# A change to a kernel

A Trainium2 kernel in Tile for eight cores. Each change is traced through the code before it is run; then its result is given, and at the end why.

## The inputs

From the reference program:

~~~python
D_MODEL = 2048
BATCH = 1
SEQ = 256
DEPTH = 1
DEC_BATCH = 1
DEC_SEQ = 256
PAST_LEN = 128
GRID_W = 64
HEAD_DIM = 128
NA_HEADS = 8
DN_HEADS = 8
NA_WIDTH = NA_HEADS * HEAD_DIM
DN_WIDTH = DN_HEADS * HEAD_DIM
MIX_WIDTH = NA_WIDTH + DN_WIDTH
NA_ROWS_MAX = 8
NA_COLS = 16
CONV_K = 5
CHUNK = 64
D_FF = -(-8 * D_MODEL // (3 * 256)) * 256
RMS_EPS = 1e-6
L2_EPS = 1e-6
OFF_NA = 0
OFF_DN = OFF_NA + 3 * NA_WIDTH
OFF_Z = OFF_DN + 3 * DN_WIDTH
OFF_B = OFF_Z + DN_WIDTH
OFF_A = OFF_B + 2 * DN_HEADS
IN_COLS = OFF_A + 2 * DN_HEADS
kernel_name = "hybrid_na_gdn_encoder"
_drawn_inputs = setup_float32
def setup_float32(seed: int = 0) -> dict:
    key = jax.random.key(0)
    ks = jax.random.split(key, 16)
    f32 = jnp.float32
    nrm = lambda k, shape, fan_in: jax.random.normal(k, shape, f32) * (fan_in ** -0.5)
    gain = lambda k, shape: 1.0 + 0.02 * jax.random.normal(k, shape, f32)
    dt = jnp.exp(jax.random.uniform(ks[7], (DEPTH, 2, DN_HEADS), f32,
                                    math.log(1e-3), math.log(1e-1)))
    return {
        "x_prompt": jax.random.normal(ks[0], (BATCH, SEQ, D_MODEL), f32),
        "x_sample": jax.random.normal(ks[1], (DEC_BATCH, DEC_SEQ, D_MODEL), f32),
        "norm_mix_w": gain(ks[2], (DEPTH, D_MODEL)),
        "w_in": nrm(ks[3], (DEPTH, D_MODEL, IN_COLS), D_MODEL),
        "na_rpb": 0.02 * jax.random.normal(ks[4], (DEPTH, NA_HEADS, 2 * NA_ROWS_MAX - 1, 2 * NA_COLS - 1), f32),
        "dn_conv_w": nrm(ks[5], (DEPTH, CONV_K, 3 * DN_WIDTH), CONV_K),
        "dn_A_log": jnp.log(jax.random.uniform(ks[6], (DEPTH, 2, DN_HEADS), f32, 1.0, 16.0)),
        "dn_dt_bias": dt + jnp.log(-jnp.expm1(-dt)),
        "dn_norm_w": gain(ks[8], (DEPTH, HEAD_DIM)),
        "w_out": nrm(ks[9], (DEPTH, MIX_WIDTH, D_MODEL), MIX_WIDTH),
        "norm_ffn_w": gain(ks[10], (DEPTH, D_MODEL)),
        "w_gate": nrm(ks[11], (DEPTH, D_MODEL, D_FF), D_MODEL),
        "w_up": nrm(ks[12], (DEPTH, D_MODEL, D_FF), D_MODEL),
        "w_down": nrm(ks[13], (DEPTH, D_FF, D_MODEL), D_FF),
        "final_norm_w": gain(ks[14], (D_MODEL,)),
    }
def setup_float32(seed=0):
    import zlib
    import numpy as np
    out = dict(_drawn_inputs(seed))
    spreads = {}
    factors = {'norm_mix_w': 3.866,
     'na_rpb': 45.881,
     'dn_norm_w': 6.195,
     'norm_ffn_w': 11.796,
     'final_norm_w': 7.759}
    for name, (base, spread) in spreads.items():
        noise = np.random.default_rng([zlib.crc32(name.encode()), seed]).standard_normal(out[name].shape)
        drawn = base * np.exp(spread * noise) if base else spread * noise
        out[name] = __import__('jax').numpy.asarray(drawn.astype(out[name].dtype))
    for name, factor in factors.items():
        out[name] = (out[name] * factor).astype(out[name].dtype)
    return out
def setup_inputs():
    return {k: jnp.asarray(v).astype(jnp.bfloat16) for k, v in setup_float32(0).items()}
~~~

## The kernel

This version passes the check below. Parts that the changes do not touch are left out, as marked.

~~~python
import itertools
import numpy as np
import ml_dtypes
import concourse.bass as bass
from concourse import mybir
_A8 = ("core_a", "core_b", "hbm")
BF = mybir.dt.bfloat16
F32 = mybir.dt.float32
ACT = mybir.ActivationFunctionType
ALU = mybir.AluOpType
AX = mybir.AxisListType
P = 128
OFF_DN, OFF_Z, OFF_B = 3072, 6144, 7168
LEVELS = (2, 4, 8, 16, 32, 64)
NEG = -1e30
BIG = 29952.0
def input_shard_spec():
    return {
        "na_rpb": (None, _A8, None, None),
        "dn_A_log": (None, None, _A8),
        "dn_dt_bias": (None, None, _A8),
        "w_out": (None, None, _A8),
        "norm_ffn_w": (None, _A8),
        "w_gate": (None, None, _A8),
        "w_up": (None, None, _A8),
        "w_down": (None, None, _A8),
        "final_norm_w": (_A8,),
    }
# ... lines 29 to 31 left out
    ident = (i == j).astype(np.float32)
    flip = (((j // 64) == (i // 64)) & ((j % 64) + (i % 64) == 63)).astype(np.float32)
    incl = [(j <= i).astype(np.float32), (j >= i).astype(np.float32)]
    one = np.ones((P, P), np.float32)
    def lvl(b):
        same = (j // (2 * b)) == (i // (2 * b))
        low = same & ((j // b) % 2 == 1) & ((i // b) % 2 == 0)
        return -low.astype(np.float32)
# ... lines 40 to 51 left out
class _Root:
    def __init__(self, mem, name, shape, dt, off):
        self.mem, self.name, self.shape, self.dt, self.off, self.tile = mem, name, shape, dt, off, None
    def get(self):
        if self.tile is None:
            self.tile = self.mem.pool.tile(self.shape, self.dt, name=self.name, tag=self.name, bufs=1, offset=self.off)
        return self.tile
class _SB:
    def __init__(self, root, make, view):
        self.root, self.make, self.view = root, make, view
    def __getitem__(self, key):
        return _SB(self.root, lambda r: self.make(r)[key], self.view[key])
    def _call(self, name, a, k):
        return _SB(self.root, lambda r: getattr(self.make(r), name)(*a, **k), getattr(self.view, name)(*a, **k))
    def rearrange(self, *a, **k):
        return self._call("rearrange", a, k)
    def unsqueeze(self, *a, **k):
        return self._call("unsqueeze", a, k)
    def to_broadcast(self, *a, **k):
        return self._call("to_broadcast", a, k)
    def bitcast(self, *a, **k):
        return self._call("bitcast", a, k)
    @property
    def shape(self):
        return self.view.shape
    @property
    def dtype(self):
        return self.view.dtype
    def real(self):
        return self.make(self.root.get())
class Mem:
    def __init__(self, shadow, cap):
        self.shadow, self.pool, self.free_list, self.live = shadow, None, [(0, cap)], {}
# ... lines 85 to 97 left out
    def t(self, name, shape, dt=BF, bufs=1, high=False):
        size = int(np.prod(shape[1:])) * (2 if dt == BF else 4)
        size = -(-size // 32) * 32
        off = self._take(size * bufs, high)
        self.live[name] = (off, size * bufs)
        tiles = []
        for b in range(bufs):
            nm = f"{name}r{b}"
            root = _Root(self, nm, list(shape), dt, off + b * size)
            sh = self.shadow.tile(list(shape), dt, name="s_" + nm, tag="s_" + nm, bufs=1, offset=off + b * size)
            tiles.append(_SB(root, lambda r: r, sh))
        return tiles[0] if bufs == 1 else itertools.cycle(tiles).__next__
    def free(self, *names):
        for n in names:
            off, size = self.live.pop(n)
            self.free_list.append((off, off + size))
        merged = []
        for a, b in sorted(self.free_list):
            if merged and merged[-1][1] == a:
                merged[-1] = (merged[-1][0], b)
            else:
                merged.append((a, b))
        self.free_list = merged
class _PT:
    def __init__(self, shape, dt, tag):
        self.shape, self.dt, self.tag, self.real, self.left, self.held = list(shape), dt, tag, None, 0, False
    def __getitem__(self, key):
        return _PS(self, key)
class _PS:
    def __init__(self, root, key):
        self.root, self.key = root, key
        self.shape = np.broadcast_to(np.int8(0), root.shape)[key].shape
def _free(ap):
    return int(np.prod(ap.shape[1:]))
class Rec:
    LAT = {"PE": 0.19, "DVE": 0.13, "ACT": 0.20, "POOL": 0.10, "DMA": 1.35, "COLL": 0.25}
    SLOTS = {"mm": 3, "dn": 5}
    def __init__(self, tc, nc, ps, mem):
        self.tc, self.nc, self.ps, self.mem = tc, nc, ps, mem
        self.ops, self.w, self.r, self.pw, self.pr = [], {}, {}, {}, {}
        self.bias = 0
    def pages(self, ap):
        base, ap = ap.root.off, ap.view
        es = 4 if ap.dtype == F32 else 2
        dims = [list(d) for d in ap.ap]
        off = ap.offset % dims[0][0] if dims[0][0] else ap.offset
        idx = np.array([off])
        for st, n in dims[1:]:
            if st:
                idx = (idx[:, None] + st * np.arange(n)[None, :]).ravel()
        return np.unique((base + idx * es) // 32)
    def op(self, eng, fn, outs, ins, dur, table=None, after=()):
        i = len(self.ops)
        deps, psum = set(after), set()
        for aps, wr in ((ins, False), (outs, True)):
            for ap in aps:
                if isinstance(ap, _PS):
                    root = ap.root
                    psum.add(root)
                    if wr:
                        deps.update(self.pr.get(root, ()))
                    if root in self.pw:
                        deps.add(self.pw[root])
                else:
                    for p in self.pages(ap):
                        if p in self.w:
                            deps.add(self.w[p])
                        if wr:
                            deps.update(self.r.get(p, ()))
        for ap in ins:
            if isinstance(ap, _PS):
                self.pr.setdefault(ap.root, []).append(i)
            else:
                for p in self.pages(ap):
                    self.r.setdefault(p, []).append(i)
        for ap in outs:
            if isinstance(ap, _PS):
                self.pw[ap.root] = i
                self.pr[ap.root] = []
            else:
                for p in self.pages(ap):
                    self.w[p] = i
                    self.r[p] = []
        for root in psum:
            root.left += 1
        deps.discard(i)
        self.ops.append(dict(eng=eng, fn=fn, deps=deps, psum=psum, dur=dur, table=table, prio=i + self.bias))
        return i
    def run(self):
        ops = self.ops
        users = [[] for _ in ops]
        need = [len(o["deps"]) for o in ops]
        ready = [0.0] * len(ops)
        for i, o in enumerate(ops):
# ... lines 192 to 199 left out
        free = dict(self.SLOTS)
        waiting = {t: [] for t in free}
        for o in ops:
            for r in o["psum"]:
                if r not in waiting[r.tag]:
                    waiting[r.tag].append(r)
        table, start, done = "exp", [None] * len(ops), 0
        while done < len(ops):
            best = None
            for e, q in queue.items():
                cand = None
                for i in q:
                    o = ops[i]
                    if any(not r.held and free[r.tag] < (1 if waiting[r.tag][0] is r else 2) for r in o["psum"]):
                        continue
                    t = max(busy[e], ready[i])
# ... lines 216 to 249 left out
        E = mybir.EngineType
# ... lines 251 to 253 left out
    def real(self, a):
        if isinstance(a, _PS):
            root = a.root
            if root.real is None:
                root.real = self.ps.tile(root.shape, root.dt, tag=root.tag, bufs=self.SLOTS[root.tag], name=root.tag)
            return root.real[a.key]
        return a.real() if isinstance(a, _SB) else a
class Eng:
    TABLE = {ACT.Exp: "exp", ACT.Tanh: "exp", ACT.Ln: "ln", ACT.Silu: "silu"}
    def __init__(self, rec, name, eng):
        self.rec, self.name, self.eng = rec, name, eng
    def cost(self, method, out, ins):
        n = _free(out)
        aps = [out] + ins
        if self.name == "PE":
            return max(0.512e-3 * n, 0.04)
        if self.name == "ACT":
            return 0.07 + n / 1200.0
        fast = all(not isinstance(a, _PS) and a.dtype == BF for a in aps)
        if self.name == "DVE":
            if method == "tensor_reduce":
                n = _free(ins[0])
            rate = 1.0 if not fast else (4.0 if method in ("tensor_scalar", "tensor_copy") else 2.0 if method == "tensor_tensor" else 1.0)
            return 0.066 + n / (960.0 * rate)
        return 0.1 + n * 2.0e-3
    def __getattr__(self, method):
        def call(*args, **kw):
            rec = self.rec
            fn = getattr(self.eng, method)
            outs = [kw["out"]] if "out" in kw else [args[0]]
            if kw.get("accum_out") is not None:
                outs.append(kw["accum_out"])
            rest = list(args if "out" in kw else args[1:]) + [v for k, v in kw.items() if k not in ("out", "accum_out")]
            ins = [a for a in rest if isinstance(a, (_PS, _SB))]
            table = None
            if self.name == "ACT":
                table = next((self.TABLE[a] for a in rest if not isinstance(a, (_PS, _SB)) and a in self.TABLE), None)
            dur = self.cost(method, outs[0], ins)
            if ALU.pow in [a for a in rest if not isinstance(a, (_PS, _SB))]:
                dur = 0.25 + 0.2 * _free(outs[0])
            def issue():
                return fn(*[rec.real(a) for a in args], **{k: rec.real(v) for k, v in kw.items()})
            return rec.op(self.name, issue, outs, ins, dur, table)
        return call
def kernel(tc, ins, outs):
# ... lines 299 to 304 left out
    w_in = ins["w_in"][0]
# ... lines 306 to 309 left out
    mem = Mem(shadow.enter_context(tc.sbuf_pool(name="shadow", bufs=1)), 206 * 1024)
    ps = es.enter_context(tc.psum_pool(name="ps", bufs=1))
    M = mem.t
    rec = Rec(tc, nc, ps, mem)
    V_, S_, G_, T_ = (Eng(rec, n, e) for n, e in (("DVE", nc.vector), ("ACT", nc.scalar), ("POOL", nc.gpsimd), ("PE", nc.tensor)))
    hold = {}
    def dma(out, in_, cost, eng=None, after_h=False):
        eng = eng or nc.sync
        store = not isinstance(out, _SB)
        def issue():
            ins_ = eng.dma_start(out=rec.real(out), in_=rec.real(in_))
            if after_h:
                tc.add_manual_dep(ins_.ins, hold["ins"].ins.name, mybir.DependencyInfo(mybir.DependencyClass.Sync, mybir.DependencyReason.DATA), reason="h exchange first")
        return rec.op("DMA", issue, [] if store else [out], [in_] if isinstance(in_, _SB) else [], cost, after=[hold["op"]] if after_h else ())
    def mm_ps(shape, dt=F32):
        return _PT(shape, dt, "mm")
    def dn_ps(shape, dt=F32):
        return _PT(shape, dt, "dn")
    def tok(t):
        return slice(t * P, (t + 1) * P)
    def bc(col):
        return col.to_broadcast([P, P])
    x = M("x", [P, 4, 2048])
    scr = M("scr", [P, 1024], bufs=4)
    early = M("early", [P, 512])
    ident, ones = early[:, 0:128], early[:, 128:256]
    incl = early[:, 256:512]
# ... lines 337 to 339 left out
    wba = M("wba", [P, 16, 32])
    wb4 = M("wb4", [P, 16, 4])
    dg = M("dg", [P, 15, P])
# ... lines 343 to 346 left out
    hs = M("hs", [P, 4])
# ... lines 348 to 353 left out
    def load_x(T):
        dma(x[:, T], xv[T // 2][T % 2], 1.58)
    def wsrc(off):
        return w_in[:, bass.ds(pid * P + off, P)].rearrange("(k p) c -> p k c", p=P)
    def load_w(name, off):
        dma(wts[name][:], wsrc(off), 2.91)
        return wts[name]
    cw = ins["dn_conv_w"][0].rearrange("j (g c) -> (j g) c", g=3)
    dma(early[:], early_d[:, :], 0.4, nc.scalar)
    dma(rows[0:16], ins["norm_mix_w"][0].rearrange("(k p) -> k p", p=P), 0.02, nc.scalar)
    dma(hs[:, 0:2], ins["dn_A_log"][0].rearrange("d h -> (d h)").partition_broadcast(P), 0.06, nc.scalar)
    dma(hs[:, 2:4], ins["dn_dt_bias"][0].rearrange("d h -> (d h)").partition_broadcast(P), 0.06, nc.scalar)
    load_x(0)
    load_x(1)
    dma(wba[:], w_in[:, OFF_B:OFF_B + 32].rearrange("(k p) c -> p k c", p=P), 0.9)
    load_x(2)
    load_x(3)
    dma(rows2[0:15], cw[:, bass.ds(pid * P, P)], 0.02, nc.gpsimd)
    dma(rows2[15:17], ins["norm_ffn_w"][0].rearrange("(k p) -> k p", p=P), 0.02, nc.gpsimd)
    dma(rows2[17:18], ins["dn_norm_w"][:, :], 0.02, nc.gpsimd)
    wk = load_w("wk", OFF_DN + 1024)
    wq = load_w("wq", OFF_DN)
    dma(late[:], late_d[:, :], 1.6)
    wv = load_w("wv", OFF_DN + 2048)
    dma(wtm[:, :, 128:256], wsrc(OFF_Z), 2.91)
    dma(wtm[:, :, 0:128], wsrc(2048), 2.91)
    wnq = load_w("wnq", 0)
    wnk = load_w("wnk", 1024)
# ... lines 382 to 401 left out
    mh = M("mh", [P, 4], F32)
    mt = M("mt", [P, 2, 2, P])
    G_.memset(mh[:], -0.5)
    G_.memset(mt[:], 0.0)
    for d in range(2):
        V_.tensor_scalar(out=mt[:, d, d], in0=incl[:, tok(d)], scalar1=BIG, scalar2=-BIG, op0=ALU.mult, op1=ALU.add)
    rt_ps = dn_ps([P, 34], BF)
    T_.transpose(rt_ps[:, 0:16], rows[:], ident[0:16, 0:16])
    wmix = M("wmix", [P, 16], F32)
    V_.tensor_copy(out=wmix[:], in_=rt_ps[:, 0:16])
    colv = M("colv", [P, 18], F32)
    wffn, wdn = colv[:, 15:17], colv[:, 17:18]
    eA = M("eA", [P, 2], F32)
    S_.activation(eA[:], hs[:, 0:2], ACT.Exp)
    def late_consts():
        rt2 = dn_ps([P, 18], BF)
        T_.transpose(rt2[:], rows2[:], ident[0:18, 0:18])
        V_.tensor_copy(out=colv[:], in_=rt2[:])
        for g in (1, 0, 2):
            for jj in range(5):
                k = 3 * jj + g
                S_.activation(dg[:, k], ident, ACT.Copy, scale=colv[:, k:k + 1])
    def pick_ba():
        rec.op("POOL", lambda: nc.gpsimd.tensor_copy(out=wb4[:].real().unsqueeze(3), in_=wba[:].real().rearrange("p k (m h) -> p k m h", h=8)[:, :, :, bass.ds(pid, 1)]), [wb4[:]], [wba[:]], 0.25)
    def split(name, src, n):
        hl = M(name, [P, 2, n])
        V_.tensor_copy(out=hl[:, 0], in_=src)
        V_.tensor_tensor(out=hl[:, 1], in0=src, in1=hl[:, 0], op=ALU.subtract)
        return hl
    def rowbc(out, hl, c, rhs, start=True, stop=True):
        for h in range(2):
            T_.matmul(out, lhsT=bc(hl[:, h, c:c + 1]), rhs=rhs, start=start and h == 0, stop=stop and h == 1)
    def rsq(out, in_, mul, add, n):
        V_.tensor_scalar(out=out, in0=in_, scalar1=float(mul), scalar2=float(add), op0=ALU.mult, op1=ALU.add)
        G_.tensor_tensor(out=out, in0=out, in1=mh[:, 0:n], op=ALU.pow)
    xT = [M(f"xT{s}", [P, 16, 256]) for s in range(2)]
    ss1 = [M(f"ss1{s}", [P, 2, 2], F32) for s in range(2)]
    rs1 = [M(f"rs1{s}", [P, 2], F32) for s in range(2)]
    dgx = [M(f"dgx{s}", [P, 2, P]) for s in range(2)]
    def front(s):
        for t in range(2):
            a, b = scr(), scr()
            xt = x[:, 2 * s + t]
            S_.activation(a[:], xt[:, 0:1024], ACT.Square, accum_out=ss1[s][:, 0, t:t + 1])
            V_.scalar_tensor_tensor(out=b[:], in0=xt[:, 1024:2048], scalar=1.0, in1=xt[:, 1024:2048], op0=ALU.mult, op1=ALU.mult, accum_out=ss1[s][:, 1, t:t + 1])
        V_.tensor_tensor(out=rs1[s][:], in0=ss1[s][:, 0], in1=ss1[s][:, 1], op=ALU.add)
        rsq(rs1[s][:], rs1[s][:], 1.0 / 2048, 1e-6, 2)
        for t in range(2):
            V_.tensor_scalar(out=dgx[s][:, t], in0=ident, scalar1=rs1[s][:, t:t + 1], scalar2=None, op0=ALU.mult)
        for k in range(16):
            tp = dn_ps([P, 256])
            for t in range(2):
                T_.matmul(tp[:, tok(t)], lhsT=x[:, 2 * s + t, k * P:(k + 1) * P], rhs=dgx[s][:, t], start=True, stop=True)
            if k % 2 == 0:
                V_.tensor_scalar(out=xT[s][:, k], in0=tp[:], scalar1=wmix[:, k:k + 1], scalar2=None, op0=ALU.mult)
            else:
                S_.activation(xT[s][:, k], tp[:], ACT.Copy, scale=wmix[:, k:k + 1])
    beta = [M(f"beta{s}", [P, 2, 2], F32) for s in range(2)]
    DT = [M(f"DT{s}", [P, 2, 384]) for s in range(2)]
    U = M("U", [P, 2, 384], F32)
    def decay(s):
        bp = dn_ps([P, 2, 4])
        for t in range(2):
            for k in range(16):
                T_.matmul(bp[:, t], lhsT=xT[s][:, k, tok(t)], rhs=wb4[:, k], start=(k == 0), stop=(k == 15))
        sx = M(f"sx{s}", [P, 2, 2], F32)
        V_.tensor_tensor(out=sx[:], in0=bp[:, :, 2:4], in1=hs[:, 2:4].unsqueeze(1).to_broadcast([P, 2, 2]), op=ALU.add)
        S_.activation(beta[s][:], bp[:, :, 0:2], ACT.Tanh, scale=0.5)
        sa = M(f"sa{s}", [P, 2, 2], F32)
        V_.scalar_tensor_tensor(out=sa[:], in0=sx[:], scalar=-1.0, in1=sx[:], op0=ALU.mult, op1=ALU.max)
        S_.activation(sa[:], sa[:], ACT.Exp, scale=-1.0)
        S_.activation(sa[:], sa[:], ACT.Ln, bias=1.0)
        V_.tensor_scalar(out=beta[s][:], in0=beta[s][:], scalar1=0.5, scalar2=0.5, op0=ALU.mult, op1=ALU.add)
        gg = M(f"gg{s}", [P, 2, 2], F32)
        V_.scalar_tensor_tensor(out=gg[:], in0=sx[:], scalar=0.0, in1=sa[:], op0=ALU.max, op1=ALU.add)
        V_.scalar_tensor_tensor(out=gg[:], in0=gg[:], scalar=-1.0, in1=eA[:].unsqueeze(1).to_broadcast([P, 2, 2]), op0=ALU.mult, op1=ALU.mult)
        gh = split(f"ggh{s}", gg[:].rearrange("p a b -> p (a b)"), 4)
        gcp = dn_ps([P, 2, 2])
        gcc = M(f"gcc{s}", [P, 2, 2], F32)
        def colsum(out, tri, c, start, stop):
            for h in range(2):
                T_.matmul(out, lhsT=tri, rhs=gh[:, h, c:c + 1], start=start and h == 0, stop=stop and h == 1)
        for d in range(2):
            a, b = d, 1 - d
            colsum(gcp[:, a, d:d + 1], incl[:, tok(d)], 2 * a + d, True, True)
            colsum(gcp[:, b, d:d + 1], incl[:, tok(d)], 2 * b + d, True, False)
            colsum(gcp[:, b, d:d + 1], ones, 2 * a + d, False, True)
        V_.tensor_copy(out=gcc[:], in_=gcp[:])
        for d in range(2):
            a, b = d, 1 - d
            gr = dn_ps([P, 256])
            rowbc(gr[:, tok(a)], gh, 2 * a + d, incl[:, tok(d)])
            rowbc(gr[:, tok(b)], gh, 2 * a + d, ones, stop=False)
            rowbc(gr[:, tok(b)], gh, 2 * b + d, incl[:, tok(d)], start=False)
            V_.scalar_tensor_tensor(out=U[:, d, 0:256], in0=gr[:], scalar=gcc[:, a, d:d + 1], in1=mt[:, d].rearrange("p a c -> p (a c)"), op0=ALU.subtract, op1=ALU.min)
            V_.scalar_tensor_tensor(out=U[:, d, 256:384], in0=gr[:, tok(b)], scalar=gcc[:, b, d:d + 1], in1=mt[:, d, d], op0=ALU.subtract, op1=ALU.min)
            S_.activation(DT[s][:, d], U[:, d], ACT.Exp)
    def proj(w, s):
        pt = mm_ps([P, 256])
        for k in range(16):
            T_.matmul(pt[:], lhsT=w[:, k], rhs=xT[s][:, k], start=(k == 0), stop=(k == 15))
        return pt
    pres = {}
# ... lines 505 to 521 left out
        V_.scalar_tensor_tensor(out=r[:], in0=t[:], scalar=1.0, in1=cp[:], op0=ALU.add, op1=ALU.mult)
        return r
    k2, q2, NT, QM, rk, e2 = {}, {}, {}, {}, {}, {}
    XZ, Y, kp = {}, {}, {}
    def ntv(s, d, m):
        b = d if m == 0 else 2
        return NT[s][:, d, b * P:(b + 1) * P]
    def keys(s):
        k2[s] = conv_silu(wk, 1, s)
        sq = M(f"sqk{s}", [P, 256])
        S_.activation(sq[:], k2[s][:], ACT.Square)
        sp = dn_ps([P, 2])
        for t in range(2):
            T_.matmul(sp[:, t:t + 1], lhsT=sq[:, tok(t)], rhs=ones[:, 0:1], start=True, stop=True)
        rk[s] = M(f"rk{s}", [P, 2], F32)
        rsq(rk[s][:], sp[:], 1.0, 4e-6, 2)
        f = M(f"f{s}", [P, 2, 2], F32)
        V_.tensor_tensor(out=f[:], in0=beta[s][:], in1=rk[s][:].unsqueeze(2).to_broadcast([P, 2, 2]), op=ALU.mult)
        fh = split(f"fh{s}", f[:].rearrange("p a b -> p (a b)"), 4)
        kp[s] = M(f"kp{s}", [P, 2, 256])
        NT[s] = M(f"NT{s}", [P, 2, 384])
        for d in range(2):
            a, b = d, 1 - d
            fp = dn_ps([P, 256])
            for t in range(2):
                rowbc(fp[:, tok(t)], fh, 2 * t + d, ident)
            V_.tensor_tensor(out=kp[s][:, d], in0=fp[:], in1=k2[s][:], op=ALU.mult)
            gp = dn_ps([P, 384])
            T_.matmul(gp[:, 256:384], lhsT=k2[s][:, tok(b)], rhs=kp[s][:, d, tok(b)], start=True, stop=True)
            T_.matmul(gp[:, 0:256], lhsT=k2[s][:, tok(a)], rhs=kp[s][:, d], start=True, stop=True)
            V_.scalar_tensor_tensor(out=NT[s][:, d, 256:384], in0=gp[:, 256:384], scalar=rk[s][:, b:b + 1], in1=DT[s][:, d, 256:384], op0=ALU.mult, op1=ALU.mult)
            V_.scalar_tensor_tensor(out=NT[s][:, d, 0:256], in0=gp[:, 0:256], scalar=rk[s][:, a:a + 1], in1=DT[s][:, d, 0:256], op0=ALU.mult, op1=ALU.mult)
    def queries(s):
        q2[s] = conv_silu(wq, 0, s)
        sq = M(f"sqq{s}", [P, 256])
        S_.activation(sq[:], q2[s][:], ACT.Square)
        sp = dn_ps([P, 2])
        for t in range(2):
            T_.matmul(sp[:, t:t + 1], lhsT=sq[:, tok(t)], rhs=ones[:, 0:1], start=True, stop=True)
        e2[s] = M(f"e2{s}", [P, 2], F32)
        V_.tensor_scalar(out=e2[s][:], in0=sp[:], scalar1=512e-6, scalar2=2.048e-9, op0=ALU.mult, op1=ALU.add)
        QM[s] = M(f"QM{s}", [P, 2, 384])
        gq = dn_ps([P, 2, 256])
        for j in range(2):
            T_.matmul(gq[:, j], lhsT=k2[s][:, tok(j)], rhs=q2[s][:], start=True, stop=True)
        for d in range(2):
            a, b = d, 1 - d
            V_.scalar_tensor_tensor(out=QM[s][:, d, 256:384], in0=gq[:, b, tok(b)], scalar=rk[s][:, b:b + 1], in1=DT[s][:, d, 256:384], op0=ALU.mult, op1=ALU.mult)
            V_.scalar_tensor_tensor(out=QM[s][:, d, 0:256], in0=gq[:, a], scalar=rk[s][:, a:a + 1], in1=DT[s][:, d, 0:256], op0=ALU.mult, op1=ALU.mult)
    AL = {}
    def inv_start(s, d):
        X = M(f"X{s}{d}", [P, 2, P])
        Z = M(f"Z{s}{d}", [P, 2, P])
        XZ[s, d] = X, Z
        Y[s, d] = M(f"Y{s}{d}", [P, 2, P], bufs=2)
        AL[s, d] = M(f"AL{s}{d}", [P, len(LEVELS), 2, P])
        nv = NT[s][:, d].rearrange("p (b c) -> p b c", b=3)[:, d::2 - d]
        V_.tensor_tensor(out=Z[:], in0=nv, in1=first[:, d].unsqueeze(1).to_broadcast([P, 2, P]), op=ALU.mult)
        V_.tensor_tensor(out=Z[:], in0=Z[:], in1=ident.unsqueeze(1).to_broadcast([P, 2, P]), op=ALU.add)
        for li in range(len(LEVELS)):
            eng = V_ if li == 0 else G_
            eng.tensor_tensor(out=AL[s, d][:, li], in0=nv, in1=lvm[li][:, 1 - d].unsqueeze(1).to_broadcast([P, 2, P]), op=ALU.mult)
        xp = dn_ps([P, 2, P], BF)
        for m in range(2):
            T_.transpose(xp[:, m], Z[:, m], ident)
        S_.copy(X[:], xp[:])
    def inv_level(s, d, li):
        X, Z = XZ[s, d]
        yp = dn_ps([P, 2, P])
        for m in range(2):
            T_.matmul(yp[:, m], lhsT=AL[s, d][:, li, m], rhs=X[:, m], start=True, stop=True)
        y = Y[s, d]()
        S_.copy(y[:], yp[:])
        if li < len(LEVELS) - 1:
            xp = dn_ps([P, 2, P])
            for m in range(2):
                T_.matmul(xp[:, m], lhsT=Z[:, m], rhs=y[:, m], start=True, stop=True)
            V_.tensor_tensor(out=X[:], in0=xp[:], in1=X[:], op=ALU.add)
        zp = dn_ps([P, 2, P])
        for m in range(2):
            T_.matmul(zp[:, m], lhsT=y[:, m], rhs=Z[:, m], start=True, stop=True)
        V_.tensor_tensor(out=Z[:], in0=zp[:], in1=Z[:], op=ALU.add)
    vna = M("vna", [P, 4, P])
    bv, zg = {}, {}
    def values(s):
        v2 = conv_silu(wv, 2, s)
        vp = dn_ps([P, 2, P], BF)
        for t in range(2):
            T_.transpose(vp[:, t], v2[:, tok(t)], ident)
        bv[s] = M(f"bv{s}", [P, 2, 2, P])
        hb_ = M(f"hbeta{s}", [P, 2, 2], F32)
        V_.tensor_scalar(out=hb_[:], in0=beta[s][:], scalar1=0.5, scalar2=None, op0=ALU.mult)
        for t in range(2):
            for d in range(2):
                S_.activation(bv[s][:, d, t], vp[:, t], ACT.Copy, scale=hb_[:, t, d:d + 1])
    def tmajor(s):
        zt = M(f"zt{s}", [P, 2, P], F32)
        zg[s] = M(f"zg{s}", [P, 2, P], F32)
        for t in range(2):
            pt = mm_ps([P, 256])
            for k in range(16):
                T_.matmul(pt[:], lhsT=xT[s][:, k, tok(t)], rhs=wtm[:, k], start=(k == 0), stop=(k == 15))
            S_.copy(vna[:, 2 * s + t], pt[:, 0:128])
            S_.activation(zt[:, t], pt[:, 128:256], ACT.Tanh, scale=0.5)
            V_.scalar_tensor_tensor(out=zg[s][:, t], in0=zt[:, t], scalar=1.0, in1=pt[:, 128:256], op0=ALU.add, op1=ALU.mult)
    def gather(dst, src, cost):
        def issue():
            to, mine = rec.real(dst), rec.real(src)
            with tc.collective(replica_groups=G8, shared_outs=[to], sems=1) as cc:
                (recv,) = cc.sems
                inc = cc.remote_dma_broadcast_einops(to, mine, remote_sem=recv, repeat="R p f -> S p R f")
                cc.wait_inc(recv, inc, acquire=[to])
        rec.op("COLL", issue, [dst], [src], cost)
    ys = [M(f"ys{s}", [P, 2, 256]) for s in range(2)]
    scr2 = M("scr2", [P, P], F32, bufs=2)
    def solve(s):
        Vv = M(f"V{s}", [P, 2, 2, P])
        R = M(f"R{s}", [P, 2, P])
# ... lines 640 to 661 left out
        V_.scalar_tensor_tensor(out=fo[:], in0=fo[:], scalar=1.0 / 32, in1=e2[s][:], op0=ALU.mult, op1=ALU.add)
        G_.tensor_tensor(out=fo[:], in0=fo[:], in1=mh[:, 0:2], op=ALU.pow)
# ... lines 664 to 674 left out
    def na_proj(s):
        pt = proj(wnq, s)
        S_.activation(nqk[:, s, 0], pt[:], ACT.Copy, scale=128.0 ** -0.5)
        pt = proj(wnk, s)
        S_.copy(nqk[:, s, 1], pt[:])
    def na_bias():
        rbv = rb[:].rearrange("p q r c -> p (q r) c")
        G_.tensor_tensor(out=rm[:], in0=rbv, in1=valid.unsqueeze(1).to_broadcast([P, 8, 64]), op=ALU.mult)
        G_.tensor_tensor(out=rm[:], in0=rm[:], in1=negm.unsqueeze(1).to_broadcast([P, 8, 64]), op=ALU.add)
    def na_attn(s):
        PT = PT_r()
# ... lines 686 to 699 left out
        yp = mm_ps([P, 256])
# ... lines 701 to 703 left out
    def hold_copy(out, in_):
        def issue():
            hold["ins"] = nc.vector.tensor_copy(out=rec.real(out), in_=rec.real(in_))
        hold["op"] = rec.op("DVE", issue, [out], [in_], 0.33)
# ... lines 708 to 710 left out
    def outproj(s):
# ... lines 712 to 717 left out
        for t in range(2):
            T = 2 * s + t
# ... lines 720 to 730 left out
        V_.tensor_copy(out=hT[s][:, 512:514], in_=ss2[s][:])
        V_.tensor_tensor(out=hT[s][:, 514:516], in0=ss2[s][:], in1=hT[s][:, 512:514], op=ALU.subtract)
        gather(hall[s][:], hT[s][:], 4.6)
        V_.tensor_reduce(out=rs2[s][:], in_=hall[s][:, :, 512:516].rearrange("p r (x t) -> p t r x", x=2), axis=AX.XY, op=ALU.add)
        rsq(rs2[s][:], rs2[s][:], 1.0 / 2048, 1e-6, 2)
        rh = split(f"rs2h{s}", rs2[s][:], 2)
        rp2 = dn_ps([P, 256])
        for t in range(2):
            rowbc(rp2[:, tok(t)], rh, t, ident)
        hold_copy(rb2[s][:], rp2[:])
    front(0)
    pick_ba()
    decay(0)
    late_consts()
    front(1)
    mem.free("x", "scr", "rows", "rows2")
    for s in range(2):
        yall[s] = M(f"yall{s}", [P, 8, 512])
    for s in range(2):
        if s == 1:
            decay(1)
        keys(s)
        for d in range(2):
            inv_start(s, d)
        if s == 0:
            queries(s)
        for li in range(len(LEVELS)):
            for d in range(2):
                inv_level(s, d, li)
        if s == 1:
            mem.free("NT0", "QM0", "kp0", "bv0", "V0", "R0", *[f"{n}0{d}" for n in ("X", "Z", "Y", "AL") for d in range(2)])
            queries(s)
        values(s)
        tmajor(s)
# ... lines 765 to 781 left out
        G_.tensor_copy(out=whf[:, :, 64 * m:64 * m + 64], in_=wgu[:, :, m, 640:704])
# ... lines 783 to 805 left out
        def kt(k):
            return hall[s][:, k // 2, (k % 2) * 256:(k % 2) * 256 + 256]
# ... lines 808 to 811 left out
        V_.tensor_tensor(out=hr[:], in0=gp[0:64], in1=rb2[s][0:64], op=ALU.mult)
        S_.activation(hsl[:], hr[:], ACT.Silu)
        V_.tensor_tensor(out=hu[:], in0=gp[64:128], in1=rb2[s][64:128], op=ALU.mult)
        V_.tensor_tensor(out=ah[:], in0=hsl[:], in1=hu[:], op=ALU.mult)
# ... lines 816 to 828 left out
            gather(al[f][:], am[:, f], 3.4)
        aall.append(al)
        ahalf.append(ahp)
    mem.free("hall0", "wout", "xcol")
    ho_r = M("ho", [P, 256], F32, bufs=2)
    pay_r = M("pay", [P, 129], F32, bufs=2)
    scr4 = M("scr4", [P, 256], F32, bufs=2)
    ot_r = M("ot", [P, 8, 256], bufs=2)
    fin_r = M("fin", [P, 8, 129], F32, bufs=2)
    rs3_r = M("rs3", [P, 1], F32, bufs=4)
    for s in range(2):
        al = aall[s]
        for t in range(2):
            T = 2 * s + t
# ... lines 843 to 851 left out
            if True:
                ho, pay, fin, rs3, ot = ho_r(), pay_r(), fin_r(), rs3_r(), ot_r()
                V_.tensor_tensor(out=ho[:], in0=dp[:], in1=h32[s][:, t], op=ALU.add)
                S_.activation(scr4()[:], ho[:], ACT.Square, accum_out=pay[:, 128:129])
                V_.tensor_tensor(out=pay[:, 0:128].bitcast(BF), in0=ho[:], in1=wfin[:], op=ALU.mult)
                gather(fin[:], pay[:], 3.3)
                V_.tensor_reduce(out=rs3[:], in_=fin[:, :, 128:129].rearrange("p r o -> p (r o)"), axis=AX.X, op=ALU.add)
                rsq(rs3[:], rs3[:], 1.0 / 2048, 1e-6, 1)
                for hf in range(2):
                    V_.tensor_scalar(out=ot[:, 4 * hf:4 * hf + 4], in0=fin[:, 4 * hf:4 * hf + 4, 0:128].bitcast(BF), scalar1=rs3[:], scalar2=None, op0=ALU.mult)
                    eng = nc.sync if hf == 0 else nc.scalar
                    dma(outs[s][0][t * P:(t + 1) * P, hf * 1024:hf * 1024 + 1024], ot[:, 4 * hf:4 * hf + 4].rearrange("p r c -> p (r c)"), 0.8, eng)
    shadow.close()
    mem.pool = es.enter_context(tc.sbuf_pool(name="sb", bufs=1))
    rec.run()
    es.close()
~~~

## The check

Each version is built for the chip and then run in the instruction-level simulator with its race detector on. The run must end, and the outputs must be finite and agree with the reference within bounds. A version can fail by a data race, a semaphore race, a deadlock, NaN or inf, wrong values, a read of memory that it has not written, or a refusal by the build. The simulator fills memory that was never written with NaN and refuses most reads of bytes that still belong to an earlier tile. Tile gives a tile its slot at its first write; tiles of one tag take their slots in the order in which the code first writes them, while other ready work may be reordered; a deadlock over slots is found when the kernel is built. The race detector takes semaphore waits and drains, with what follows from them, as order. Queue order serves between TensorE's matmuls and transposes, except in the row-tile case below; on another engine it does not order a compute instruction's write after an earlier compute instruction's read, whatever the distance. It also counts as data races, when nothing orders them, two engines on one PSUM bank and 32-partition quadrant, reads included; two matmuls from different row tiles of one tiling mode into one bank and quadrant; and two Pool instructions in which different Q7 cores both read or both write the same 16 partitions, the cores being counted from each operand's start partition. A wait on an engine's compute instruction covers its earlier compute instructions. Most reads of SBUF or PSUM bytes last written under another tensor's name are refused, padding included.

## Change 1, to the kernel above

~~~diff
--- before.py
+++ after.py
@@ -14,6 +14,7 @@
 LEVELS = (2, 4, 8, 16, 32, 64)
 NEG = -1e30
 BIG = 29952.0
+N_WARM = 18
 def input_shard_spec():
     return {
         "na_rpb": (None, _A8, None, None),
@@ -135,7 +136,7 @@
     def __init__(self, tc, nc, ps, mem):
         self.tc, self.nc, self.ps, self.mem = tc, nc, ps, mem
         self.ops, self.w, self.r, self.pw, self.pr = [], {}, {}, {}, {}
-        self.bias = 0
+        self.bias, self.extra, self.owner, self.uses = 0, (), {}, {}
     def pages(self, ap):
         base, ap = ap.root.off, ap.view
         es = 4 if ap.dtype == F32 else 2
@@ -148,7 +149,7 @@
         return np.unique((base + idx * es) // 32)
     def op(self, eng, fn, outs, ins, dur, table=None, after=()):
         i = len(self.ops)
-        deps, psum = set(after), set()
+        deps, psum = set(after) | set(self.extra), set()
         for aps, wr in ((ins, False), (outs, True)):
             for ap in aps:
                 if isinstance(ap, _PS):
@@ -159,7 +160,13 @@
                     if root in self.pw:
                         deps.add(self.pw[root])
                 else:
+                    root = ap.root
                     for p in self.pages(ap):
+                        old = self.owner.get(p)
+                        if old is not root:
+                            if old is not None:
+                                deps.update(self.uses[old])
+                            self.owner[p] = root
                         if p in self.w:
                             deps.add(self.w[p])
                         if wr:
@@ -180,6 +187,9 @@
                     self.r[p] = []
         for root in psum:
             root.left += 1
+        for ap in outs + ins:
+            if isinstance(ap, _SB):
+                self.uses.setdefault(ap.root, set()).add(i)
         deps.discard(i)
         self.ops.append(dict(eng=eng, fn=fn, deps=deps, psum=psum, dur=dur, table=table, prio=i + self.bias))
         return i
@@ -262,20 +272,28 @@
     TABLE = {ACT.Exp: "exp", ACT.Tanh: "exp", ACT.Ln: "ln", ACT.Silu: "silu"}
     def __init__(self, rec, name, eng):
         self.rec, self.name, self.eng = rec, name, eng
-    def cost(self, method, out, ins):
+    def cost(self, method, out, ins, accum):
         n = _free(out)
-        aps = [out] + ins
+        psum = any(isinstance(a, _PS) for a in [out] + ins)
+        col = any(_free(a) == 1 for a in ins) and n > 1
         if self.name == "PE":
-            return max(0.512e-3 * n, 0.04)
+            return max(0.512e-3 * n, 0.02)
         if self.name == "ACT":
-            return 0.07 + n / 1200.0
-        fast = all(not isinstance(a, _PS) and a.dtype == BF for a in aps)
+            return 0.05 + n / 1200.0 + (0.0 if psum else 0.043) + (0.095 if col else 0.0) + (0.093 if accum else 0.0)
         if self.name == "DVE":
             if method == "tensor_reduce":
                 n = _free(ins[0])
-            rate = 1.0 if not fast else (4.0 if method in ("tensor_scalar", "tensor_copy") else 2.0 if method == "tensor_tensor" else 1.0)
-            return 0.066 + n / (960.0 * rate)
-        return 0.1 + n * 2.0e-3
+            dts = [a.root.dt if isinstance(a, _PS) else a.dtype for a in [out] + ins if _free(a) > 1]
+            rate = 1.0
+            if all(d == BF for d in dts):
+                if method in ("tensor_scalar", "tensor_copy"):
+                    rate = 2.0 if psum else 4.0
+                elif method == "tensor_tensor" and not psum:
+                    rate = 2.0
+            return 0.068 + n / (960.0 * rate) + (0.06 if col else 0.0)
+        if method == "memset":
+            return 0.03 + n * 0.83e-3
+        return 0.145 + n * (0.95e-3 if method == "tensor_copy" else 1.875e-3)
     def __getattr__(self, method):
         def call(*args, **kw):
             rec = self.rec
@@ -288,9 +306,9 @@
             table = None
             if self.name == "ACT":
                 table = next((self.TABLE[a] for a in rest if not isinstance(a, (_PS, _SB)) and a in self.TABLE), None)
-            dur = self.cost(method, outs[0], ins)
+            dur = self.cost(method, outs[0], ins, len(outs) > 1)
             if ALU.pow in [a for a in rest if not isinstance(a, (_PS, _SB))]:
-                dur = 0.25 + 0.2 * _free(outs[0])
+                dur = 0.35 + 0.16 * _free(outs[0])
             def issue():
                 return fn(*[rec.real(a) for a in args], **{k: rec.real(v) for k, v in kw.items()})
             return rec.op(self.name, issue, outs, ins, dur, table)
@@ -365,13 +383,13 @@
     dma(hs[:, 2:4], ins["dn_dt_bias"][0].rearrange("d h -> (d h)").partition_broadcast(P), 0.06, nc.scalar)
     load_x(0)
     load_x(1)
-    dma(wba[:], w_in[:, OFF_B:OFF_B + 32].rearrange("(k p) c -> p k c", p=P), 0.9)
     load_x(2)
     load_x(3)
     dma(rows2[0:15], cw[:, bass.ds(pid * P, P)], 0.02, nc.gpsimd)
     dma(rows2[15:17], ins["norm_ffn_w"][0].rearrange("(k p) -> k p", p=P), 0.02, nc.gpsimd)
     dma(rows2[17:18], ins["dn_norm_w"][:, :], 0.02, nc.gpsimd)
     wk = load_w("wk", OFF_DN + 1024)
+    dma(wba[:], w_in[:, OFF_B:OFF_B + 32].rearrange("(k p) c -> p k c", p=P), 0.9)
     wq = load_w("wq", OFF_DN)
     dma(late[:], late_d[:, :], 1.6)
     wv = load_w("wv", OFF_DN + 2048)
@@ -405,6 +423,11 @@
     G_.memset(mt[:], 0.0)
     for d in range(2):
         V_.tensor_scalar(out=mt[:, d, d], in0=incl[:, tok(d)], scalar1=BIG, scalar2=-BIG, op0=ALU.mult, op1=ALU.add)
+    warm = M("warm", [P, 512])
+    V_.memset(warm[:], 0.0)
+    wp = mm_ps([P, 512])
+    for _ in range(N_WARM):
+        T_.matmul(wp[:], lhsT=warm[:, 0:128], rhs=warm[:], start=True, stop=True)
     rt_ps = dn_ps([P, 34], BF)
     T_.transpose(rt_ps[:, 0:16], rows[:], ident[0:16, 0:16])
     wmix = M("wmix", [P, 16], F32)
@@ -420,7 +443,7 @@
         for g in (1, 0, 2):
             for jj in range(5):
                 k = 3 * jj + g
-                S_.activation(dg[:, k], ident, ACT.Copy, scale=colv[:, k:k + 1])
+                (V_ if g == 1 else G_).tensor_scalar(out=dg[:, k], in0=ident, scalar1=colv[:, k:k + 1], scalar2=None, op0=ALU.mult)
     def pick_ba():
         rec.op("POOL", lambda: nc.gpsimd.tensor_copy(out=wb4[:].real().unsqueeze(3), in_=wba[:].real().rearrange("p k (m h) -> p k m h", h=8)[:, :, :, bass.ds(pid, 1)]), [wb4[:]], [wba[:]], 0.25)
     def split(name, src, n):
@@ -438,16 +461,18 @@
     ss1 = [M(f"ss1{s}", [P, 2, 2], F32) for s in range(2)]
     rs1 = [M(f"rs1{s}", [P, 2], F32) for s in range(2)]
     dgx = [M(f"dgx{s}", [P, 2, P]) for s in range(2)]
-    def front(s):
+    def front(s, dg_op=None):
         for t in range(2):
             a, b = scr(), scr()
             xt = x[:, 2 * s + t]
+            rec.extra = [dg_op] if s == 1 else []
             S_.activation(a[:], xt[:, 0:1024], ACT.Square, accum_out=ss1[s][:, 0, t:t + 1])
             V_.scalar_tensor_tensor(out=b[:], in0=xt[:, 1024:2048], scalar=1.0, in1=xt[:, 1024:2048], op0=ALU.mult, op1=ALU.mult, accum_out=ss1[s][:, 1, t:t + 1])
+            rec.extra = []
         V_.tensor_tensor(out=rs1[s][:], in0=ss1[s][:, 0], in1=ss1[s][:, 1], op=ALU.add)
         rsq(rs1[s][:], rs1[s][:], 1.0 / 2048, 1e-6, 2)
         for t in range(2):
-            V_.tensor_scalar(out=dgx[s][:, t], in0=ident, scalar1=rs1[s][:, t:t + 1], scalar2=None, op0=ALU.mult)
+            op = V_.tensor_scalar(out=dgx[s][:, t], in0=ident, scalar1=rs1[s][:, t:t + 1], scalar2=None, op0=ALU.mult)
         for k in range(16):
             tp = dn_ps([P, 256])
             for t in range(2):
@@ -456,45 +481,53 @@
                 V_.tensor_scalar(out=xT[s][:, k], in0=tp[:], scalar1=wmix[:, k:k + 1], scalar2=None, op0=ALU.mult)
             else:
                 S_.activation(xT[s][:, k], tp[:], ACT.Copy, scale=wmix[:, k:k + 1])
-    beta = [M(f"beta{s}", [P, 2, 2], F32) for s in range(2)]
+        return op
+    beta4 = M("beta4", [P, 4, 2], F32)
+    gg = M("gg", [P, 4, 2], F32)
+    gcc = M("gcc", [P, 4, 2], F32)
+    gh = M("gh", [P, 2, 8])
+    beta = [beta4[:, 2 * s:2 * s + 2] for s in range(2)]
     DT = [M(f"DT{s}", [P, 2, 384]) for s in range(2)]
     U = M("U", [P, 2, 384], F32)
-    def decay(s):
-        bp = dn_ps([P, 2, 4])
-        for t in range(2):
+    sx = M("sx", [P, 4, 2], F32)
+    sa = M("sa", [P, 4, 2], F32)
+    def decays():
+        bp = dn_ps([P, 4, 4])
+        for T in range(4):
             for k in range(16):
-                T_.matmul(bp[:, t], lhsT=xT[s][:, k, tok(t)], rhs=wb4[:, k], start=(k == 0), stop=(k == 15))
-        sx = M(f"sx{s}", [P, 2, 2], F32)
-        V_.tensor_tensor(out=sx[:], in0=bp[:, :, 2:4], in1=hs[:, 2:4].unsqueeze(1).to_broadcast([P, 2, 2]), op=ALU.add)
-        S_.activation(beta[s][:], bp[:, :, 0:2], ACT.Tanh, scale=0.5)
-        sa = M(f"sa{s}", [P, 2, 2], F32)
+                T_.matmul(bp[:, T], lhsT=xT[T // 2][:, k, tok(T % 2)], rhs=wb4[:, k], start=(k == 0), stop=(k == 15))
+        V_.tensor_tensor(out=sx[:], in0=bp[:, :, 2:4], in1=hs[:, 2:4].unsqueeze(1).to_broadcast([P, 4, 2]), op=ALU.add)
+        S_.activation(beta4[:], bp[:, :, 0:2], ACT.Tanh, scale=0.5)
         V_.scalar_tensor_tensor(out=sa[:], in0=sx[:], scalar=-1.0, in1=sx[:], op0=ALU.mult, op1=ALU.max)
         S_.activation(sa[:], sa[:], ACT.Exp, scale=-1.0)
         S_.activation(sa[:], sa[:], ACT.Ln, bias=1.0)
-        V_.tensor_scalar(out=beta[s][:], in0=beta[s][:], scalar1=0.5, scalar2=0.5, op0=ALU.mult, op1=ALU.add)
-        gg = M(f"gg{s}", [P, 2, 2], F32)
+        V_.tensor_scalar(out=beta4[:], in0=beta4[:], scalar1=0.5, scalar2=0.5, op0=ALU.mult, op1=ALU.add)
         V_.scalar_tensor_tensor(out=gg[:], in0=sx[:], scalar=0.0, in1=sa[:], op0=ALU.max, op1=ALU.add)
-        V_.scalar_tensor_tensor(out=gg[:], in0=gg[:], scalar=-1.0, in1=eA[:].unsqueeze(1).to_broadcast([P, 2, 2]), op0=ALU.mult, op1=ALU.mult)
-        gh = split(f"ggh{s}", gg[:].rearrange("p a b -> p (a b)"), 4)
-        gcp = dn_ps([P, 2, 2])
-        gcc = M(f"gcc{s}", [P, 2, 2], F32)
+        V_.scalar_tensor_tensor(out=gg[:], in0=gg[:], scalar=-1.0, in1=eA[:].unsqueeze(1).to_broadcast([P, 4, 2]), op0=ALU.mult, op1=ALU.mult)
+        g8 = gg[:].rearrange("p a b -> p (a b)")
+        V_.tensor_copy(out=gh[:, 0], in_=g8)
+        V_.tensor_tensor(out=gh[:, 1], in0=g8, in1=gh[:, 0], op=ALU.subtract)
+        gcp = dn_ps([P, 4, 2])
         def colsum(out, tri, c, start, stop):
             for h in range(2):
                 T_.matmul(out, lhsT=tri, rhs=gh[:, h, c:c + 1], start=start and h == 0, stop=stop and h == 1)
+        for s in range(2):
+            for d in range(2):
+                a, b = 2 * s + d, 2 * s + 1 - d
+                colsum(gcp[:, a, d:d + 1], incl[:, tok(d)], 2 * a + d, True, True)
+                colsum(gcp[:, b, d:d + 1], incl[:, tok(d)], 2 * b + d, True, False)
+                colsum(gcp[:, b, d:d + 1], ones, 2 * a + d, False, True)
+        V_.tensor_copy(out=gcc[:], in_=gcp[:])
+    def decay_rows(s):
         for d in range(2):
             a, b = d, 1 - d
-            colsum(gcp[:, a, d:d + 1], incl[:, tok(d)], 2 * a + d, True, True)
-            colsum(gcp[:, b, d:d + 1], incl[:, tok(d)], 2 * b + d, True, False)
-            colsum(gcp[:, b, d:d + 1], ones, 2 * a + d, False, True)
-        V_.tensor_copy(out=gcc[:], in_=gcp[:])
-        for d in range(2):
-            a, b = d, 1 - d
+            A, B = 2 * s + a, 2 * s + b
             gr = dn_ps([P, 256])
-            rowbc(gr[:, tok(a)], gh, 2 * a + d, incl[:, tok(d)])
-            rowbc(gr[:, tok(b)], gh, 2 * a + d, ones, stop=False)
-            rowbc(gr[:, tok(b)], gh, 2 * b + d, incl[:, tok(d)], start=False)
-            V_.scalar_tensor_tensor(out=U[:, d, 0:256], in0=gr[:], scalar=gcc[:, a, d:d + 1], in1=mt[:, d].rearrange("p a c -> p (a c)"), op0=ALU.subtract, op1=ALU.min)
-            V_.scalar_tensor_tensor(out=U[:, d, 256:384], in0=gr[:, tok(b)], scalar=gcc[:, b, d:d + 1], in1=mt[:, d, d], op0=ALU.subtract, op1=ALU.min)
+            rowbc(gr[:, tok(a)], gh, 2 * A + d, incl[:, tok(d)])
+            rowbc(gr[:, tok(b)], gh, 2 * A + d, ones, stop=False)
+            rowbc(gr[:, tok(b)], gh, 2 * B + d, incl[:, tok(d)], start=False)
+            V_.scalar_tensor_tensor(out=U[:, d, 0:256], in0=gr[:], scalar=gcc[:, A, d:d + 1], in1=mt[:, d].rearrange("p a c -> p (a c)"), op0=ALU.subtract, op1=ALU.min)
+            V_.scalar_tensor_tensor(out=U[:, d, 256:384], in0=gr[:, tok(b)], scalar=gcc[:, B, d:d + 1], in1=mt[:, d, d], op0=ALU.subtract, op1=ALU.min)
             S_.activation(DT[s][:, d], U[:, d], ACT.Exp)
     def proj(w, s):
         pt = mm_ps([P, 256])
@@ -536,7 +569,7 @@
         rk[s] = M(f"rk{s}", [P, 2], F32)
         rsq(rk[s][:], sp[:], 1.0, 4e-6, 2)
         f = M(f"f{s}", [P, 2, 2], F32)
-        V_.tensor_tensor(out=f[:], in0=beta[s][:], in1=rk[s][:].unsqueeze(2).to_broadcast([P, 2, 2]), op=ALU.mult)
+        V_.tensor_tensor(out=f[:], in0=beta[s], in1=rk[s][:].unsqueeze(2).to_broadcast([P, 2, 2]), op=ALU.mult)
         fh = split(f"fh{s}", f[:].rearrange("p a b -> p (a b)"), 4)
         kp[s] = M(f"kp{s}", [P, 2, 256])
         NT[s] = M(f"NT{s}", [P, 2, 384])
@@ -569,11 +602,12 @@
             V_.scalar_tensor_tensor(out=QM[s][:, d, 256:384], in0=gq[:, b, tok(b)], scalar=rk[s][:, b:b + 1], in1=DT[s][:, d, 256:384], op0=ALU.mult, op1=ALU.mult)
             V_.scalar_tensor_tensor(out=QM[s][:, d, 0:256], in0=gq[:, a], scalar=rk[s][:, a:a + 1], in1=DT[s][:, d, 0:256], op0=ALU.mult, op1=ALU.mult)
     AL = {}
+    Yz = M("Yz", [P, 2, len(LEVELS), 2, P])
+    G_.memset(Yz[:], 0.0)
     def inv_start(s, d):
         X = M(f"X{s}{d}", [P, 2, P])
         Z = M(f"Z{s}{d}", [P, 2, P])
         XZ[s, d] = X, Z
-        Y[s, d] = M(f"Y{s}{d}", [P, 2, P], bufs=2)
         AL[s, d] = M(f"AL{s}{d}", [P, len(LEVELS), 2, P])
         nv = NT[s][:, d].rearrange("p (b c) -> p b c", b=3)[:, d::2 - d]
         V_.tensor_tensor(out=Z[:], in0=nv, in1=first[:, d].unsqueeze(1).to_broadcast([P, 2, P]), op=ALU.mult)
@@ -587,20 +621,26 @@
         S_.copy(X[:], xp[:])
     def inv_level(s, d, li):
         X, Z = XZ[s, d]
-        yp = dn_ps([P, 2, P])
+        b = LEVELS[li]
+        n = 64 // b
+        y = Yz[:, d, li]
+        def half(ap, h):
+            return ap.rearrange("p (n h c) -> p n h c", h=2, c=b)[:, :, h]
+        def halves(ap, h):
+            return ap.rearrange("p m (n h c) -> p m n h c", h=2, c=b)[:, :, :, h]
+        yp = dn_ps([P, 2, n, b])
         for m in range(2):
-            T_.matmul(yp[:, m], lhsT=AL[s, d][:, li, m], rhs=X[:, m], start=True, stop=True)
-        y = Y[s, d]()
-        S_.copy(y[:], yp[:])
+            T_.matmul(yp[:, m], lhsT=AL[s, d][:, li, m], rhs=half(X[:, m], d), start=True, stop=True)
+        S_.copy(halves(y, d), yp[:])
         if li < len(LEVELS) - 1:
-            xp = dn_ps([P, 2, P])
+            xp = dn_ps([P, 2, n, b])
             for m in range(2):
-                T_.matmul(xp[:, m], lhsT=Z[:, m], rhs=y[:, m], start=True, stop=True)
-            V_.tensor_tensor(out=X[:], in0=xp[:], in1=X[:], op=ALU.add)
-        zp = dn_ps([P, 2, P])
+                T_.matmul(xp[:, m], lhsT=Z[:, m], rhs=half(y[:, m], d), start=True, stop=True)
+            V_.tensor_tensor(out=halves(X[:], d), in0=xp[:], in1=halves(X[:], d), op=ALU.add)
+        zp = dn_ps([P, 2, n, b])
         for m in range(2):
-            T_.matmul(zp[:, m], lhsT=y[:, m], rhs=Z[:, m], start=True, stop=True)
-        V_.tensor_tensor(out=Z[:], in0=zp[:], in1=Z[:], op=ALU.add)
+            T_.matmul(zp[:, m], lhsT=y[:, m], rhs=half(Z[:, m], 1 - d), start=True, stop=True)
+        V_.tensor_tensor(out=halves(Z[:], 1 - d), in0=zp[:], in1=halves(Z[:], 1 - d), op=ALU.add)
     vna = M("vna", [P, 4, P])
     bv, zg = {}, {}
     def values(s):
@@ -610,7 +650,7 @@
             T_.transpose(vp[:, t], v2[:, tok(t)], ident)
         bv[s] = M(f"bv{s}", [P, 2, 2, P])
         hb_ = M(f"hbeta{s}", [P, 2, 2], F32)
-        V_.tensor_scalar(out=hb_[:], in0=beta[s][:], scalar1=0.5, scalar2=None, op0=ALU.mult)
+        V_.tensor_scalar(out=hb_[:], in0=beta[s], scalar1=0.5, scalar2=None, op0=ALU.mult)
         for t in range(2):
             for d in range(2):
                 S_.activation(bv[s][:, d, t], vp[:, t], ACT.Copy, scale=hb_[:, t, d:d + 1])
@@ -738,17 +778,15 @@
         for t in range(2):
             rowbc(rp2[:, tok(t)], rh, t, ident)
         hold_copy(rb2[s][:], rp2[:])
-    front(0)
+    front(1, front(0))
     pick_ba()
-    decay(0)
     late_consts()
-    front(1)
+    decays()
     mem.free("x", "scr", "rows", "rows2")
     for s in range(2):
         yall[s] = M(f"yall{s}", [P, 8, 512])
     for s in range(2):
-        if s == 1:
-            decay(1)
+        decay_rows(s)
         keys(s)
         for d in range(2):
             inv_start(s, d)
@@ -758,7 +796,7 @@
             for d in range(2):
                 inv_level(s, d, li)
         if s == 1:
-            mem.free("NT0", "QM0", "kp0", "bv0", "V0", "R0", *[f"{n}0{d}" for n in ("X", "Z", "Y", "AL") for d in range(2)])
+            mem.free("NT0", "QM0", "kp0", "bv0", "V0", "R0", *[f"{n}0{d}" for n in ("X", "Z", "AL") for d in range(2)])
             queries(s)
         values(s)
         tmajor(s)
@@ -829,6 +867,8 @@
             gather(al[f][:], am[:, f], 3.4)
         aall.append(al)
         ahalf.append(ahp)
+    eps = M("eps", [P, 1], F32)
+    G_.memset(eps[:], 1e-6)
     mem.free("hall0", "wout", "xcol")
     ho_r = M("ho", [P, 256], F32, bufs=2)
     pay_r = M("pay", [P, 129], F32, bufs=2)
@@ -856,11 +896,16 @@
                 V_.tensor_tensor(out=pay[:, 0:128].bitcast(BF), in0=ho[:], in1=wfin[:], op=ALU.mult)
                 gather(fin[:], pay[:], 3.3)
                 V_.tensor_reduce(out=rs3[:], in_=fin[:, :, 128:129].rearrange("p r o -> p (r o)"), axis=AX.X, op=ALU.add)
-                rsq(rs3[:], rs3[:], 1.0 / 2048, 1e-6, 1)
+                S_.activation(rs3[:], rs3[:], ACT.Ln, scale=1.0 / 2048, bias=eps[:])
+                S_.activation(rs3[:], rs3[:], ACT.Exp, scale=-0.5)
+                for lo, hi, eng in ((0, 4, V_), (6, 8, S_), (4, 6, V_)):
+                    src, dst = fin[:, lo:hi, 0:128].bitcast(BF), ot[:, lo:hi]
+                    if eng is V_:
+                        V_.tensor_scalar(out=dst, in0=src, scalar1=rs3[:], scalar2=None, op0=ALU.mult)
+                    else:
+                        S_.activation(dst, src, ACT.Copy, scale=rs3[:])
                 for hf in range(2):
-                    V_.tensor_scalar(out=ot[:, 4 * hf:4 * hf + 4], in0=fin[:, 4 * hf:4 * hf + 4, 0:128].bitcast(BF), scalar1=rs3[:], scalar2=None, op0=ALU.mult)
-                    eng = nc.sync if hf == 0 else nc.scalar
-                    dma(outs[s][0][t * P:(t + 1) * P, hf * 1024:hf * 1024 + 1024], ot[:, 4 * hf:4 * hf + 4].rearrange("p r c -> p (r c)"), 0.8, eng)
+                    dma(outs[s][0][t * P:(t + 1) * P, hf * 1024:hf * 1024 + 1024], ot[:, 4 * hf:4 * hf + 4].rearrange("p r c -> p (r c)"), 0.8, nc.sync if hf == 0 else nc.scalar)
     shadow.close()
     mem.pool = es.enter_context(tc.sbuf_pool(name="sb", bufs=1))
     rec.run()
~~~

### Trace

1. Hunks in order.
   - `N_WARM = 18`: a new constant.
   - `Rec`: gains `extra`, `owner` and `uses`. The first op on a page under a new root now also depends on every recorded use of the old root.
   - `cost` and the pow duration: only planned times change.
   - The `wba` load moves behind `wk`.
   - `warm` [P,512] and PSUM tile `wp` (tag mm, one full bank) with 18 matmuls.
   - `dg` columns: written by DVE (g == 1) or Pool instead of ACT.
   - `front`: takes `dg_op` and returns an op index.
   - `decay(s)` splits into `decays()` over four token tiles and `decay_rows(s)`; `beta4`, `gg`, `gcc`, `gh`, `sx`, `sa` become single tiles.
   - `Yz` [P,2,6,2,128] replaces the rotating `Y`; `inv_level` works on column halves.
   - Call order and the free list change.
   - The tail uses `eps`, Ln and Exp, and three scaling ops on `ot`.

2. Recorder. Can `self.uses[old]` miss its key, or can an edge point forward? `owner[p] = root` is set inside an op, and that same op then runs `self.uses.setdefault(ap.root, set()).add(i)` for all its operands. A later op finds the key. A missing key would need one op to touch two roots on one page; `t` rounds sizes up to 32 bytes, the page size, so simultaneously live roots share none. Every added index is below `i`, and `dg_op` comes from `front(0)`, which Python evaluates before `front(1, ...)`. Since all added edges run backward, no cycle arises. The body of `run` is partly left out.

3. Warm-up. `V_.memset(warm[:], 0.0)` writes all 512 columns before the matmuls read `warm[:, 0:128]` and `warm[:]`. `wp` takes 512 × 4 = 2048 bytes, one bank; 3 mm plus 5 dn slots still make 8 banks. Each matmul has `start=True`. Does the next user of that bank race? `pw` chains the 18 writes, nothing reads `wp`, and mm tiles shown are first written by PE, whose MATMULs complete in program order by the Trainium skill's tensor-engine page. That leaves no open pair.

4. `dg`. Is Pool allowed these operands? `ident` and `dg[:, k]` are SBUF bf16 and `colv[:, k:k + 1]` is SBUF fp32 [P,1], copied out of PSUM by DVE before. No PSUM operand reaches Pool. All start at partition 0, so each Q7 core keeps its own 16 partitions. All 15 k values are still covered by g in (1,0,2), jj 0..4. The Trainium skill does not say whether Pool takes a pointer-scalar `tensor_scalar`; a small doubt remains.

5. `decays`. T = 0 gives `xT[0]`, `tok(0)`; T = 3 gives `xT[1]`, `tok(1)`. Each group writes 4 columns of `bp`. The start of T = 1 clears the bits of the bank, but group T = 0 has ended by then, because `deps.add(self.pw[root])` keeps the writes in recorded order. The data stays. `hs[:, 2:4].unsqueeze(1)` broadcasts to [P,4,2], matching `bp[:, :, 2:4]`.
   `gh` columns are `2*T + d`. For s = 0, d = 0: a = 0, b = 1, columns 0, 2, 0. For s = 1, d = 1: a = 3, b = 2, columns 7, 5, 7, all below 8. Group b starts with `stop=False` and the `ones` pair follows at once without start, so no foreign start intervenes. `decay_rows(1)` with d = 1 has A = 3, B = 2: columns 7, 7, 5 and `gcc[:, 3, 1:2]`, `gcc[:, 2, 1:2]`. These match what `decays` wrote. `mt` still takes local a and d, as it should.
   DVE and ACT both read `bp`'s bank. Unordered, that would collide; Tile serializes two engines on one bank within a tensor.

6. `beta[s]` is now `beta4[:, 2 * s:2 * s + 2]`, shape [P,2,2]. `keys` and `values` use it without `[:]`; `hb_[:, t, d:d + 1]` keeps its meaning. Any use in `solve` is left out; a further `[:]` would be legal on `_SB`.

7. `inv_level`, shapes. li = 0: b = 2, n = 32; li = 3: b = 16, n = 4; li = 5: b = 64, n = 1. `half` gives [P,n,b] from 128 columns since n·2·b = 128. `yp` is [P,2,n,b], 128 fp32 columns, 512 bytes. `halves` gives [P,2,n,b], three free dims for m, n and c. The `tensor_tensor` layout is described as three 3-D patterns, the partition coming separately, so this fits.

8. `inv_level`, algebra. Are the skipped halves really zero? For d = 0, `DT` follows `incl[0]` (j <= i). `tri` used as lhsT for a forward sum makes j the partition, so NT is upper triangular and Z is too, with X = Zᵀ lower. `AL` keeps rows in the even half, columns in the odd half of each 2b block (the building of `lvm` is left out, but the unmasked side of NT is zero). `yp = ALᵀ X` then has odd rows, and it picks even rows of X, whose nonzero columns are in the same b block: even, half 0 = d. Copying `halves(y, d)` suffices. `xp = Zᵀ y` has nonzero columns only where y has them, half d, so X is added there. `zp = yᵀ Z` takes odd rows of Z, nonzero in odd columns, half 1 - d. This is exactly `half(Z[:, m], 1 - d)`. For d = 1 both triangles mirror: y in half 1, Z in half 0. X is updated from old Z, and Z last, as before. For li = 5 the update of X is not needed.

9. `Yz`, unwritten bytes. `lhsT=y[:, m]` reads all 128 columns while ACT wrote 64. `G_.memset(Yz[:], 0.0)` is recorded ahead of all levels under the same root, so the other half holds 0. For s = 1 the same slot [d, li] is rewritten on the same half d; leftovers are therefore zeros, never s = 0 values. At b = 2 each 32-byte page mixes halves, which only adds recorder edges. Write after s = 0's PE reads is tracked on the same tile.

10. Frees. `Y00`, `Y01` leave the list along with their creation. `Yz` is not in that list, and Z, X, AL names still exist. Net growth is about 6144 + 1024 bytes less 4096 for the old Y buffers; the total cannot be formed because allocations and `_take` are left out.

11. `front`. Four `scr` buffers serve four calls per front. `rec.extra = []` is reset after the two squares. `wba` is loaded before `pick_ba` reads it. x is freed only after both fronts are recorded, and the owner edges cover `yall` on top.

12. Tail. `eps` is memset to 1e-6 before use as a [P,1] fp32 bias. exp(-0.5·ln(x/2048 + 1e-6)) equals the former power -0.5. Slices: 0:4 DVE, 6:8 ACT, 4:6 DVE cover 0..7. `fin[:, 6:8, 0:128].bitcast(BF)` is [P,2,256], as is `ot[:, 6:8]`. The second DMA reads 4:8, written by both engines, and Tile tracks both writers. The next `gather` into that `fin` must follow the ACT read too; it is recorded through `self.r` and tracked on the tile.

13. Weighing. No certain fault appears. Remaining doubts are unseen space, name clashes and the Pool `tensor_scalar`. The riskiest new access is the full read `lhsT=y[:, m]` over half-written slots, closed by `G_.memset(Yz[:], 0.0)` and the constant half d. The forecast is that the version will pass.

Verdict before the run: it passes the check (chance of passing: 82 in 100).

### Result

The version passed the check.

## Why change 1 passed

A near version deadlocked:

~~~text
concourse.bass_interp.DeadlockException: Deadlock detected!
Tile hbeta1r0_1042 (needed by I-1043, InstTensorScalarPtr from kernel.py::304) is waiting for a slot of tag 'hbeta1r0' (without tag= or offset=, a tile's tag is its name) of pool 'sb' (bufs=1); live tiles on the bytes of that tag's free slots: AL00r0_867.
Tile whfr0_1451 (needed by I-1452, InstTensorCopy from kernel.py::304) is waiting for a slot of tag 'whfr0' (without tag= or offset=, a tile's tag is its name) of pool 'sb' (bufs=1); live tiles on the bytes of that tag's free slots: dgr0_521.
If tiles on the same bytes must be live at the same time, give one of them other bytes, for example with offset= or a larger ring window.
[cut]
~~~

From that version to this one:

~~~diff
--- before.py
+++ after.py
@@ -137,5 +137,5 @@
         self.tc, self.nc, self.ps, self.mem = tc, nc, ps, mem
         self.ops, self.w, self.r, self.pw, self.pr = [], {}, {}, {}, {}
-        self.bias, self.extra = 0, ()
+        self.bias, self.extra, self.owner, self.uses = 0, (), {}, {}
     def pages(self, ap):
         base, ap = ap.root.off, ap.view
@@ -161,5 +161,11 @@
                         deps.add(self.pw[root])
                 else:
+                    root = ap.root
                     for p in self.pages(ap):
+                        old = self.owner.get(p)
+                        if old is not root:
+                            if old is not None:
+                                deps.update(self.uses[old])
+                            self.owner[p] = root
                         if p in self.w:
                             deps.add(self.w[p])
@@ -182,4 +188,7 @@
         for root in psum:
             root.left += 1
+        for ap in outs + ins:
+            if isinstance(ap, _SB):
+                self.uses.setdefault(ap.root, set()).add(i)
         deps.discard(i)
         self.ops.append(dict(eng=eng, fn=fn, deps=deps, psum=psum, dur=dur, table=table, prio=i + self.bias))
~~~

The riskiest place is the emission order over reused bytes. `mem.free` hands byte ranges to new roots while the program is still being recorded, and `run` then picks an order from planned durations. Tile gives a tile its bytes at its first write, as the check states, and only once the old tile on them is released, which needs all its accesses; the message shows new tiles waiting for live old ones.

`self.w` and `self.r` work per 32-byte page. `hb_`, 16 bytes a partition, touches one page, so page edges order it only after the users of that page of the old tile. `AL00` has six levels; matmuls on its other pages could still be planned later.

The near version stopped there: `hbeta1r0` waits while `AL00r0` is live, and `whfr0` waits on `dgr0`. The message does not name the accesses left over; likely they are reads on other pages, emitted later.

`deps.update(self.uses[old])` closes this. The first op on a page under a new root depends on every recorded use of the old root, so all of them are emitted first. `self.uses.setdefault(ap.root, set()).add(i)` supplies the list. The kernel before the change lacks these lines; likely its planned order happened to be safe, since the change alters durations, engines and call order. The near version stopped at the build, so nothing reached a chip.

The trace in hindsight. The outcome was right, but the trace reached the risk only in part. Step 2 traced `deps.update(self.uses[old])` for missing keys and forward edges, and step 11 said "the owner edges cover `yall` on top". Neither asked what fails without those edges: a small new tile emitted before the old tile's last use on other pages. Step 13 named the half-written `Yz` as the riskiest access; its memset does close that, but the near run points elsewhere.

The pass settles the open doubts about space, name clashes and the Pool `tensor_scalar` with a pointer scalar, for the build and simulator only. Step 8 rested on the left-out building of `lvm`, step 10 on left-out allocations, and step 2 on `run`, which is partly left out.

To carry over. When a recorder reorders operations over hand-placed, reused bytes and durations or call order change, check that the first write of a new tile depends on every access of the old tile there, not only on accesses to the overlapping pages.
